# A change to a kernel

A Trainium2 kernel in Tile. Each change is traced through the code before it is run; then its result is given, and at the end why.

## The inputs

From the reference program:

~~~python
D_MODEL = 1024
BATCH = 1
SEQ = 1024
DEPTH = 1
HEAD_DIM = 64
HEADS_PER_GROUP = 8
DILATED_GROUPS = ((128, 1), (512, 4), (2048, 16))
N_ATTN_HEADS = HEADS_PER_GROUP * len(DILATED_GROUPS)
ATTN_QKV_WIDTH = N_ATTN_HEADS * HEAD_DIM
ATTN_OUT_WIDTH = HEADS_PER_GROUP * HEAD_DIM
N_FOURIER_GROUPS = 4
FOURIER_GROUP_DIM = 128
FOURIER_WIDTH = N_FOURIER_GROUPS * FOURIER_GROUP_DIM
D_FF = 4 * D_MODEL
NUM_BUCKETS = 32
REL_MAX_DISTANCE = 1024
Q_OFF = 0
K_OFF = Q_OFF + ATTN_QKV_WIDTH
V_OFF = K_OFF + ATTN_QKV_WIDTH
F_OFF = V_OFF + ATTN_QKV_WIDTH
GA_OFF = F_OFF + FOURIER_WIDTH
GF_OFF = GA_OFF + D_MODEL
IN_WIDTH = GF_OFF + D_MODEL
DEEPNORM_ALPHA = (2 * DEPTH) ** 0.25
DEEPNORM_BETA = (8 * DEPTH) ** -0.25
LN_EPS = 1e-5
NEG_INF = -1e30
kernel_name = "hybrid_fourier_dilated_attn_encoder"
_drawn_inputs = setup_inputs
def setup_inputs(seed: int = 0) -> dict:
    key = jax.random.key(seed)
    ks = jax.random.split(key, 16)
    f32 = jnp.float32
    nrm = lambda k, shape, scale: jax.random.normal(k, shape, f32) * scale
    return {
        "x": nrm(ks[0], (BATCH, SEQ, D_MODEL), 1.0),
        "rel_bias": nrm(ks[1], (NUM_BUCKETS, N_ATTN_HEADS), 0.1),
        "w_in": nrm(ks[2], (DEPTH, D_MODEL, IN_WIDTH), D_MODEL ** -0.5),
        "w_fourier_out": nrm(ks[3], (DEPTH, FOURIER_WIDTH, D_MODEL), DEEPNORM_BETA * FOURIER_WIDTH ** -0.5),
        "w_attn_out": nrm(ks[4], (DEPTH, ATTN_OUT_WIDTH, D_MODEL), DEEPNORM_BETA * ATTN_OUT_WIDTH ** -0.5),
        "w_out": nrm(ks[5], (DEPTH, D_MODEL, D_MODEL), DEEPNORM_BETA * D_MODEL ** -0.5),
        "ln1_g": 1.0 + nrm(ks[6], (DEPTH, D_MODEL), 0.02),
        "ln1_b": nrm(ks[7], (DEPTH, D_MODEL), 0.02),
        "w_up": nrm(ks[8], (DEPTH, D_MODEL, D_FF), D_MODEL ** -0.5),
        "b_up": nrm(ks[9], (DEPTH, D_FF), 0.02),
        "w_down": nrm(ks[10], (DEPTH, D_FF, D_MODEL), DEEPNORM_BETA * D_FF ** -0.5),
        "b_down": nrm(ks[11], (DEPTH, D_MODEL), 0.02),
        "ln2_g": 1.0 + nrm(ks[12], (DEPTH, D_MODEL), 0.02),
        "ln2_b": nrm(ks[13], (DEPTH, D_MODEL), 0.02),
    }
def setup_inputs(seed=0):
    import zlib
    import numpy as np
    out = dict(_drawn_inputs(seed))
    spreads = {}
    factors = {'rel_bias': 8.0,
     'w_attn_out': 3.436,
     'ln1_b': 2.766,
     'b_up': 4.658,
     'b_down': 3.946,
     'ln2_g': 2.889,
     'ln2_b': 2.747}
    for name, (base, spread) in spreads.items():
        noise = np.random.default_rng([zlib.crc32(name.encode()), seed]).standard_normal(out[name].shape)
        drawn = base * np.exp(spread * noise) if base else spread * noise
        out[name] = __import__('jax').numpy.asarray(drawn.astype(out[name].dtype))
    for name, factor in factors.items():
        out[name] = (out[name] * factor).astype(out[name].dtype)
    return out
~~~

## The kernel

This version passes the check below. Parts that the changes do not touch are left out, as marked.

~~~python
import math
from contextlib import ExitStack
import numpy as np
import concourse.bass as bass
import concourse.tile as tile
from concourse import mybir
from concourse.masks import make_identity
from concourse._compat import with_exitstack
F32 = mybir.dt.float32
F32R = mybir.dt.float32r
AF = mybir.ActivationFunctionType
ALU = mybir.AluOpType
D = 1024
NEG = -1e30
ALPHA = 2 ** 0.25
EPS = 1e-5
QK_SCALE = 0.125
NE = 1024
E_OFF = (0, 384, 768)
PB = {"mm": 3, "s": 2, "pt": 2, "o": 1}
BANKS = ("mm", "mm", "mm", "s", "s", "pt", "pt", "o")
@with_exitstack
def tile_hybrid_layer(ctx, tc, a, out):
    nc = tc.nc
    const = ctx.enter_context(tc.tile_pool(name="const", bufs=1))
    ring = ctx.enter_context(tc.tile_pool(name="ring", bufs=1))
    dram = ctx.enter_context(tc.tile_pool(name="dram", bufs=1, space=bass.MemoryType.DRAM))
    psum = ctx.enter_context(tc.tile_pool(name="psum", bufs=1, space=bass.MemoryType.PSUM))
    serial = [0]
    def nm(s):
        serial[0] += 1
        return f"{s}_{serial[0]}"
    def T(tag, bufs, cols):
        def make(shape, dt=F32, name=tag):
            assert math.prod(shape[1:]) <= cols, (tag, shape)
            return ring.tile(shape, dt, tag=tag, bufs=bufs, name=nm(name))
        return make
    U = T("U", 31, 1032)
    wr = T("wr", 3, 1028)
    wh = T("wh", 5, 1024)
    wl = T("wl", 5, 1024)
    half = T("S", 8, 512)
    tmp = T("PT", 6, 514)
    def ps(tag):
        return psum.tile([128, 512], F32, tag=tag, bufs=PB[tag], name=nm("p" + tag))
    def split(src, h, l):
        nc.scalar.copy(h, src)
        nc.vector.tensor_tensor(l, src, h.bitcast(F32), op=ALU.subtract)
    def weights(src, shape):
        r = wr(shape)
        nc.sync.dma_start(r, src)
        h, l = wh(shape, F32R), wl(shape, F32R)
        split(r, h, l)
        return h, l
    def mm3(o, lh, ll, rh, rl, first, last):
        nc.tensor.matmul(o, lh, rh, start=first, stop=False)
        nc.tensor.matmul(o, lh, rl, start=False, stop=False)
        nc.tensor.matmul(o, ll, rh, start=False, stop=last)
    zero = const.tile([128, 1], F32, name="zero")
    nc.vector.memset(zero, 0.0)
    eps = const.tile([128, 1], F32, name="eps")
    nc.vector.memset(eps, EPS)
    warm = const.tile([128, 1], F32, name="warm")
    nc.scalar.copy(warm, zero)
    ident = const.tile([128, 128], F32, name="ident")
    make_identity(nc, ident)
    xh, xl = [], []
    def v_cols(g, t):
        if g == 0:
            return slice(64 + 128 * t, 192 + 128 * t)
        if g == 1:
            r, b = divmod(t, 2)
            return slice(512 * b + r, 512 * b + r + 509, 4)
        return slice(t, t + 1017, 8)
    def v_lhs(g, t, k):
        if g == 0 and t == 7:
            return xeh[:, k, :], xel[:, k, :]
        c = v_cols(g, t)
        return xh[k][:, c], xl[k][:, c]
    def v_alloc():
        return [U([128, 2, 512], name="v") for _ in range(4)]
    V = {0: v_alloc()}
    xTk = a["xT"].rearrange("(k p) n -> p k n", p=128)
    accs = [ps(t) for t in BANKS]
    vw = {}
    for k in range(8):
        x = wr([128, 1024])
        xh.append(U([128, 1024], F32R, "xh"))
        xl.append(U([128, 1024], F32R, "xl"))
        if k == 0:
            w0 = tmp([128, 512]), tmp([128, 512])
            for c in range(2):
                s = slice(512 * c, 512 * c + 512)
                nc.sync.dma_start(x[:, s], a["xT"][0:128, s])
                nc.sync.dma_start(w0[c], a["wv"][0, 0, :, c])
                split(x[:, s], xh[0][:, s], xl[0][:, s])
                vw[c] = tmp([128, 512], F32R), tmp([128, 512], F32R)
                split(w0[c], *vw[c])
            xeh, xel = U([128, 8, 128], F32R, "xe"), U([128, 8, 128], F32R, "xe")
            xer = wr([128, 8, 128])
            nc.sync.dma_start(xer[:, :, 0:64], xTk[:, :, 960:1024])
            nc.sync.dma_start(xer[:, :, 64:128], xTk[:, :, 0:64])
            split(xer, xeh, xel)
        else:
            nc.sync.dma_start(x, a["xT"][128 * k:128 * k + 128])
            split(x, xh[k], xl[k])
            if k % 2 == 0:
                w = weights(a["wv"][0, k // 2], [128, 2, 512])
                for c in range(2):
                    vw[k + c] = w[0][:, c], w[1][:, c]
        for t in range(8):
            mm3(accs[t], *v_lhs(0, t, k), *vw[k], k == 0, k == 7)
    for t in range(8):
        (nc.vector.tensor_copy if t % 2 else nc.scalar.copy)(V[0][t // 2][:, t % 2], accs[t])
    def values(g):
        V[g] = v_alloc()
        w = [weights(a["wv"][g, u], [128, 2, 512]) for u in range(4)]
        for t in range(8):
            p = ps("mm")
            for k in range(8):
                mm3(p, *v_lhs(g, t, k), w[k // 2][0][:, k % 2], w[k // 2][1][:, k % 2], k == 0, k == 7)
            (nc.vector.tensor_copy if t % 2 else nc.scalar.copy)(V[g][t // 2][:, t % 2], p)
    bd = dram.tile([24, NE], F32, name="bd")
    chan = const.tile([128, 129], F32, name="chan")
    def bias_rows():
        nc.sync.dma_start(chan, a["chan"])
        rb = const.tile([33, 24], F32, name="rb")
        nc.vector.memset(rb[32:33], NEG)
        nc.sync.dma_start(rb[0:32], a["rel_bias"])
        e = wr([33, NE])
        nc.sync.dma_start(e, a["onehot"])
        rows = U([24, NE])
        for c in range(2):
            p = ps("pt")
            nc.tensor.matmul(p[0:24], rb, e[:, 512 * c:512 * c + 512], start=True, stop=True)
            nc.vector.tensor_copy(rows[:, 512 * c:512 * c + 512], p[0:24])
        nc.sync.dma_start(bd, rows)
    def bias_tile(g, hp):
        n = 128 if g == 2 else 256
        b = tmp([128, 2, 256], name="bias")
        for hh in range(2):
            off = bd.offset + (8 * g + 2 * hp + hh) * NE + E_OFF[g]
            nc.sync.dma_start(b[:, hh, :n], bass.AP(tensor=bd.tensor, offset=off, ap=[[1, 128], [1, n]]))
        return b
    od = dram.tile([3, 4, 128, 1024], F32, name="od")
    sd = dram.tile([3, 4, 4, 1024], F32, name="sd")
    def project(g, hp):
        qk = []
        for i in range(2):
            w = weights(a["wqk"][g, hp, i], [128, 8, 128])
            t = U([128, 1024], name="qk")
            for c in range(2):
                p = ps("mm")
                for k in range(8):
                    mm3(p, w[0][:, k], w[1][:, k], xh[k][:, 512 * c:512 * c + 512],
                        xl[k][:, 512 * c:512 * c + 512], k == 0, k == 7)
                if g == 0:
                    o, v = t[:, 512 * c:512 * c + 512], p
                elif g == 1:
                    o = t.rearrange("p (r j) -> p r j", r=4)[:, :, 128 * c:128 * c + 128]
                    v = p.rearrange("p (j r) -> p r j", r=4)
                else:
                    o = t.rearrange("p (a n) -> p a n", a=8)[:, :, 64 * c:64 * c + 64]
                    v = p.rearrange("p (n a) -> p a n", a=8)
                if i == 0:
                    nc.scalar.mul(o, v, QK_SCALE)
                else:
                    nc.scalar.copy(o, v)
# ... lines 169 to 183 left out
    def attention(g, hp, q, k, bias):
        st = const.tile([128, 2, 2, 8], F32, tag="st", bufs=2, name=nm("st"))
# ... lines 186 to 209 left out
        acc = {}
# ... lines 211 to 214 left out
                p = ps("pt")
# ... lines 216 to 269 left out
        p = ps("pt")
# ... lines 271 to 273 left out
        for kh in range(4):
# ... lines 275 to 282 left out
            else:
                nc.scalar.dma_start(dst.rearrange("(q a n) -> a q n", q=4, a=8),
                                    rows.rearrange("a (q n) -> a q n", q=4))
    def proj_half(w, c, tag="mm"):
        p = ps(tag)
        for k in range(8):
            mm3(p, w[0][:, k], w[1][:, k], xh[k][:, 512 * c:512 * c + 512], xl[k][:, 512 * c:512 * c + 512],
                k == 0, k == 7)
        return p
    def gates(name, d, make):
        w = weights(a[name][d], [128, 8, 128])
        g = []
        for c in range(2):
            p = proj_half(w, c)
            s = make([128, 512], name="gate")
            nc.scalar.activation(s, p, AF.Sigmoid)
            g.append(s)
        return g
    def fourier_weights(dh):
        wa, wb, we = (wr([128, 2, 512]) for _ in range(3))
# ... lines 303 to 306 left out
        nc.vector.tensor_tensor(we, wa, wb, op=ALU.add)
        nc.vector.tensor_tensor(wb, wa, wb, op=ALU.subtract)
        w4 = {}
        for key, src in (("e", we), ("o", wb)):
# ... lines 311 to 319 left out
    todo = [(g, hp) for g in range(3) for hp in range(4)]
    cur = project(0, 0)
    bias_rows()
    for i, (g, hp) in enumerate(todo):
        bias = bias_tile(g, hp)
# ... lines 325 to 332 left out
    ad = dram.tile([3, 8, 1024], F32, name="ad")
# ... lines 334 to 342 left out
        def token(t, g):
            return t.rearrange("p (r j) -> p j r", r=(1, 4, 8)[g])
        def group(t, g):
            return t.rearrange("p (j r) -> p j r", r=(1, 4, 8)[g])
# ... lines 347 to 392 left out
            p = ps(("pt", "s")[d % 2])
# ... lines 394 to 401 left out
    mid = ps("mm")
# ... lines 403 to 411 left out
    def table(name, i, n):
        r = wr([128, 2, n])
        nc.sync.dma_start(r, a[name][i])
        h, l = U([128, 2, n], F32R, name), U([128, 2, n], F32R, name)
        nc.scalar.copy(h, r)
        nc.gpsimd.tensor_tensor(l, r, h.bitcast(F32), op=ALU.subtract)
        tables[name].append((h, l))
    accs = [ps(t) for t in ("s", "s", "pt", "pt", "o", "mm", "mm", "mm")]
    for k in range(8):
# ... lines 421 to 431 left out
        for t in range(4):
            s = slice(128 * t, 128 * t + 128)
            mm3(accs[t][:, :260], eh[:, 0, s], el[:, 0, s], ch[:, :260], cl[:, :260], k == 0, k == 7)
        for t in range(4):
            s = slice(128 * t, 128 * t + 128)
            mm3(accs[4 + t][:, :256], eh[:, 1, s], el[:, 1, s], ch[:, 260:], cl[:, 260:], k == 0, k == 7)
        if k % 2:
            table(*(("cos", 0, 514), ("cos", 1, 514), ("sin", 0, 512), ("sin", 1, 512))[k // 2])
# ... lines 440 to 442 left out
    a4h = const.tile([128, 4, 4], F32R, name="a4h")
    a4l = const.tile([128, 4, 4], F32R, name="a4l")
    for t in range(4):
        split(accs[t][:, 4:260], abh[t // 2][:, t % 2, 0:256], abl[t // 2][:, t % 2, 0:256])
        split(accs[t][:, 0:4], a4h[:, t], a4l[:, t])
    for t in range(4):
        split(accs[4 + t][:, :256], abh[t // 2][:, t % 2, 256:512], abl[t // 2][:, t % 2, 256:512])
    CC = ((0, 258), (258, 514))
    pth, ptl = U([128, 2, 514], F32R, "pth"), U([128, 2, 514], F32R, "ptl")
    qth, qtl = U([128, 2, 512], F32R, "qth"), U([128, 2, 512], F32R, "qtl")
    p4 = tmp([128, 514], F32R, "p4")
    nc.vector.tensor_copy(p4, zero.to_broadcast([128, 514]))
    for m in range(3):
        M = 4 if m == 2 else 128
        for ci, (c0, c1) in enumerate(CC):
            p = ps(("mm", "s")[ci])[:M, :c1 - c0]
            for t in range(4):
                ms = slice(0, 4) if m == 2 else slice(4 + 128 * m, 132 + 128 * m)
                if m == 2:
                    lh, ll = a4h[:, t], a4l[:, t]
                else:
                    lh, ll = (v[t // 2][:, t % 2, 128 * m:128 * m + 128] for v in (abh, abl))
                mm3(p, lh, ll, cosh[t // 2][:, t % 2, c0:c1], cosl[t // 2][:, t % 2, c0:c1], t == 0, False)
            nc.tensor.matmul(p, mh5[:, ms], alt[:, c0:c1], start=False, stop=False)
            nc.tensor.matmul(p, ml5[:, ms], alt[:, c0:c1], start=False, stop=True)
            if m < 2:
                split(p, pth[:, m, c0:c1], ptl[:, m, c0:c1])
            else:
                nc.scalar.copy(p4[0:4, c0:c1], p)
                nc.scalar.copy(p4[64:68, c0:c1], p)
                nc.vector.tensor_tensor(p4[32:36, c0:c1], p, p4[0:4, c0:c1].bitcast(F32), op=ALU.subtract)
    for m in range(2):
        p = ps("pt")
        for t in range(4):
            lh, ll = (v[t // 2][:, t % 2, 256 + 128 * m:384 + 128 * m] for v in (abh, abl))
            mm3(p, lh, ll, sinh[t // 2][:, t % 2], sinl[t // 2][:, t % 2], t == 0, t == 3)
        split(p, qth[:, m], qtl[:, m])
    merged = []
    for d in range(8):
        if d == 1:
            group_weights()
        gate = gates("wgf", d, tmp) if d else gate_f0
        if d == 3:
            w4n = fourier_weights(1)
        if d % 4 == 0:
            w4, ws = w4n
        dc = slice(128 * (d % 4), 128 * (d % 4) + 128)
        yp = []
        for c0, c1 in CC:
            p = ps("s")[:, :c1 - c0]
            for m in range(2):
                mm3(p, w4["e"][0][:, m, dc], w4["e"][1][:, m, dc], pth[:, m, c0:c1], ptl[:, m, c0:c1], m == 0, False)
            nc.tensor.matmul(p, ws[0:68, dc], p4[0:68, c0:c1], start=False, stop=True)
            yp.append(p)
        p = ps("pt")
        for m in range(2):
            mm3(p, w4["o"][0][:, m, dc], w4["o"][1][:, m, dc], qth[:, m], qtl[:, m], m == 0, m == 1)
        yq = tmp([128, 512])
        nc.scalar.copy(yq, p)
        y = U([128, 1024], name="mg")
        nc.vector.tensor_tensor(y[:, 0:258], yp[0], yq[:, 0:258], op=ALU.subtract)
        nc.vector.tensor_tensor(y[:, 258:512], yp[1][:, 0:254], yq[:, 258:512], op=ALU.subtract)
        nc.vector.tensor_copy(y[:, 512:513], yp[1][:, 254:255])
        nc.vector.tensor_tensor(y[:, 1023:766:-1], yp[0][:, 1:258], yq[:, 1:258], op=ALU.add)
        nc.vector.tensor_tensor(y[:, 766:512:-1], yp[1][:, 0:254], yq[:, 258:512], op=ALU.add)
        for c in range(2):
            s = slice(512 * c, 512 * c + 512)
            nc.vector.tensor_tensor(y[:, s], y[:, s], gate[c], op=ALU.mult)
        merged.append(y)
        if d in (1, 3, 5):
            combine(d // 2)
    gate_a0 = gates("wga", 0, tmp)
    combine(3)
    def attn_out(d, gate):
        dc = slice(128 * (d % 2), 128 * (d % 2) + 128)
        for c in range(2):
            s = slice(512 * c, 512 * c + 512)
            p = ps("s")
            for hp in range(4):
                mm3(p, wo[0][:, hp, dc], wo[1][:, hp, dc], ath[hp][:, s], atl[hp, c], hp == 0, hp == 3)
            nc.vector.tensor_tensor(gate[c], gate[c], p, op=ALU.mult)
            nc.vector.tensor_tensor(merged[d][:, s], merged[d][:, s], gate[c], op=ALU.add)
    prev = None
    for d in range(8):
        g = gates("wga", d, tmp) if d else gate_a0
        if d:
            attn_out(d - 1, prev)
        if d % 2 == 0:
            wo = weights(a["wao"][d // 2], [128, 4, 256])
        prev = g
    attn_out(7, prev)
    mgh, mgl = {}, {}
    for c in range(2):
        for d in range(8):
            if d % 2 == 0:
                mgh[c, d // 2] = U([128, 2, 512], F32R, "mgh")
                mgl[c, d // 2] = U([128, 2, 512], F32R, "mgl")
            split(merged[d][:, 512 * c:512 * c + 512], mgh[c, d // 2][:, d % 2], mgl[c, d // 2][:, d % 2])
    def row(name):
        t = U([128, 1024], name=name)
        src = a[name]
        nc.sync.dma_start(t, bass.AP(tensor=src.tensor, offset=src.offset, ap=[[0, 128], [1, 1024]]))
        return t
    def norm_stats(z, halves=(0, 1), st=None):
        if st is None:
            st = const.tile([128, 2, 6], F32, tag="lnst", bufs=2, name=nm("lnst"))
        for i in halves:
            nc.vector.bn_stats(st[:, i], z[:, 512 * i:512 * i + 512])
        return st
    def norm_scale(st, also=None):
        q = const.tile([128, 6], F32, tag="lnq", bufs=2, name=nm("lnq"))
        nc.vector.bn_aggr(q[:, 0:2], st)
        v, r, t = q[:, 1:2], q[:, 2:3], q[:, 3:4]
        nc.scalar.activation(r, v, AF.Sqrt, bias=eps)
        nc.vector.tensor_scalar(q[:, 4:5], v, EPS, None, op0=ALU.add)
        v = q[:, 4:5]
        nc.vector.reciprocal(r, r)
        nc.vector.scalar_tensor_tensor(t, r, r, v, op0=ALU.mult, op1=ALU.mult)
        nc.vector.tensor_scalar(t, t, -0.5, 1.5, op0=ALU.mult, op1=ALU.add)
        nc.vector.tensor_tensor(r, r, t, op=ALU.mult)
        if also is None:
            return q[:, 0:1], r
        nc.vector.tensor_scalar(q[:, 5:6], r, also, None, op0=ALU.mult)
        return q[:, 0:1], r, q[:, 5:6]
    g1, b1, bdn = row("ln1_g"), row("ln1_b"), row("b_down")
    nc.vector.scalar_tensor_tensor(bdn, b1, ALPHA, bdn, op0=ALU.mult, op1=ALU.add)
    bup = const.tile([128, 32], F32, name="bup")
    nc.sync.dma_start(bup, a["b_up"])
    wup = {}
    acc = []
    h1h, h1l = {}, {}
    late = []
    def transposed(hf, t, h):
        tc_ = slice(128 * t, 128 * t + 128)
        for q in range(2):
            p = ps("s")
            for i in range(4):
                k = 4 * q + i
                nc.tensor.transpose(p[:, 128 * i:128 * i + 128], h[:, 128 * k:128 * k + 128], ident)
            for i in range(2):
                dp = 2 * q + i
                if t == 0:
                    h1h[hf, dp] = U([128, 2, 512], F32R, "h1h")
                    h1l[hf, dp] = U([128, 2, 512], F32R, "h1l")
                split(p[:, 256 * i:256 * i + 256].rearrange("p (d n) -> p d n", d=2),
                      h1h[hf, dp][:, :, tc_], h1l[hf, dp][:, :, tc_])
    for hf in range(2):
        zs = [U([128, 1024], name="z") for _ in range(4)]
        for c in range(2):
            s = slice(512 * c, 512 * c + 512)
            w = [weights(a["wout"][c, u], [128, 2, 512]) for u in range(4)]
            if hf and c:
                wup[0] = weights(a["wup"][0], [128, 8, 128])
            for t in range(4):
                p = ps("mm")
                tc_ = slice(128 * t, 128 * t + 128)
                xr = tmp([128, 512])
                nc.sync.dma_start(xr, a["xr"][512 * hf + 128 * t:512 * hf + 128 * t + 128, s])
                for k in range(8):
                    mm3(p, mgh[hf, k // 2][:, k % 2, tc_], mgl[hf, k // 2][:, k % 2, tc_],
                        w[k // 2][0][:, k % 2], w[k // 2][1][:, k % 2], k == 0, k == 7)
                if len(late) > 1 or late and c == 0:
                    transposed(*late.pop(0))
                nc.vector.scalar_tensor_tensor(zs[t][:, s], xr, ALPHA, p, op0=ALU.mult, op1=ALU.add)
                if hf and c and t == 3:
                    wup[1] = weights(a["wup"][1], [128, 8, 128])
                if c == 1:
                    h = U([128, 1024], name="h1")
                    mu, r, ra = norm_scale(norm_stats(zs[t]), ALPHA)
                    nc.vector.scalar_tensor_tensor(h, zs[t], mu, g1, op0=ALU.subtract, op1=ALU.mult)
                    ac = zs[t]
                    nc.scalar.mul(ac, h, ra)
                    if t < 3:
                        nc.scalar.mul(h, h, r)
                        nc.gpsimd.tensor_tensor(h, h, b1, op=ALU.add)
                    else:
                        nc.vector.scalar_tensor_tensor(h, h, r, b1, op0=ALU.mult, op1=ALU.add)
                    nc.gpsimd.tensor_tensor(ac, ac, bdn, op=ALU.add)
                    acc.append(ac)
                    late.append((hf, t, h))
    hid = {}
    def up(fs):
        w = {f: wup[f] if f in wup else weights(a["wup"][f], [128, 8, 128]) for f in fs}
        for f in fs:
            hid[f] = U([128, 1024], F32R, "hid"), []
        for c in range(2):
            while c and late:
                transposed(*late.pop(0))
            for f in fs:
                p = ps("mm")
                for k in range(8):
                    mm3(p, w[f][0][:, k], w[f][1][:, k], h1h[c, k // 2][:, k % 2], h1l[c, k // 2][:, k % 2],
                        k == 0, k == 7)
                r, q = tmp([128, 512]), tmp([128, 512])
                nc.scalar.activation(r, p, AF.Relu, bias=bup[:, f:f + 1])
                nc.vector.tensor_tensor(q, r, r, op=ALU.mult)
                l = half([128, 512], F32R, "hidl")
                split(q, hid[f][0][:, 512 * c:512 * c + 512], l)
                hid[f][1].append(l)
    def down(fs, after):
        w = [weights(a["wdn"][f], [128, 1024]) for f in fs]
        for t in range(8):
            for c in range(2):
                s = slice(512 * c, 512 * c + 512)
                p = ps(("s", "pt")[c])
                for i, f in enumerate(fs):
                    hh, ls = hid[f]
                    mm3(p, hh[:, 128 * t:128 * t + 128], ls[t // 4][:, 128 * (t % 4):128 * (t % 4) + 128],
                        w[i][0][:, s], w[i][1][:, s], i == 0, i == len(fs) - 1)
                nc.vector.tensor_tensor(acc[t][:, s], acc[t][:, s], p, op=ALU.add)
            after(t)
    groups = [range(f, f + 2) for f in range(0, 28, 2)] + [range(28, 32)]
    up(groups[0])
    for i, fs in enumerate(groups):
        if i + 1 < len(groups):
            for f in groups[i + 1][::2]:
                up((f, f + 1))
            down(fs, lambda t: None)
        else:
            g2, b2 = row("ln2_g"), row("ln2_b")
            def finish(t):
                z = acc[t]
                mu, r = norm_scale(norm_stats(z))
                for c in range(2):
                    s = slice(512 * c, 512 * c + 512)
                    nc.vector.scalar_tensor_tensor(z[:, s], z[:, s], mu, g2[:, s], op0=ALU.subtract, op1=ALU.mult)
                    if t < 7:
                        nc.scalar.mul(z[:, s], z[:, s], r)
                        nc.gpsimd.tensor_tensor(z[:, s], z[:, s], b2[:, s], op=ALU.add)
                    else:
                        nc.vector.scalar_tensor_tensor(z[:, s], z[:, s], r, b2[:, s], op0=ALU.mult, op1=ALU.add)
                    nc.sync.dma_start(out[128 * t:128 * t + 128, s], z[:, s])
            down(fs, finish)
def onehot():
    half_ = 16
    def bucket(rel):
        rel = np.asarray(rel)
        ret = np.where(rel > 0, half_, 0)
        n = np.abs(rel)
        f = np.maximum(n, 1).astype(np.float32)
        large = 8 + (np.log(f / 8) / math.log(1024 / 8) * (half_ - 8)).astype(np.int32)
        return (ret + np.where(n < 8, n, np.minimum(large, half_ - 1))).astype(np.int32)
    e = np.zeros((33, NE), np.float32)
    for g, dil in ((0, 1), (1, 4)):
        for i in range(384):
            dd = 191 - i
            e[bucket(dd * dil) if abs(dd) <= 64 else 32, E_OFF[g] + i] = 1
    for i in range(256):
        dd = 127 - i
        e[32 if dd % 2 else bucket(dd // 2 * 16), E_OFF[2] + i] = 1
    return e
def layouts(x, rel_bias, w_in, w_fourier_out, w_attn_out, w_out, ln1_g, ln1_b, w_up, b_up, w_down, b_down, ln2_g, ln2_b):
    c = lambda v: np.ascontiguousarray(v, dtype=np.float32)
    wi = np.asarray(w_in[0])
    a = {}
# ... lines 698 to 710 left out
    a["w64"] = c(w4[:, :, 64].transpose(2, 0, 1, 3).reshape(2, 4, 512))
    n = np.arange(512)[:, None]
    k = np.arange(514)[None, :]
    ang = 2 * np.pi * ((n * k) % 1024) / 1024
    cos = np.cos(ang) * (k < 513)
    a["cos"] = c(cos.reshape(2, 2, 128, 514).transpose(0, 2, 1, 3))
    a["sin"] = c(np.sin(ang[:, :512]).reshape(2, 2, 128, 512).transpose(0, 2, 1, 3))
    a["alt"] = c(np.where(k < 513, 1 - 2 * (k % 2), 0))
    ch = np.arange(128)[:, None]
    ac = 2 * np.pi * ((ch * np.arange(65)[None]) % 128) / 128
    a["chan"] = c(np.concatenate([np.cos(ac[:, 64:65]), np.cos(ac[:, :64]),
                                  np.sin(ac[:, :64])], 1) / math.sqrt(1024 * 128))
    a["wao"] = c(np.asarray(w_attn_out[0]).reshape(4, 128, 4, 256).transpose(2, 1, 0, 3))
    a["wout"] = c(np.asarray(w_out[0]).reshape(4, 2, 128, 2, 512).transpose(3, 0, 2, 1, 4))
    a["wup"] = c(np.asarray(w_up[0]).reshape(8, 128, 32, 128).transpose(2, 1, 0, 3))
    a["wdn"] = c(np.asarray(w_down[0]).reshape(32, 128, 1024))
    a["b_up"] = c(np.asarray(b_up[0]).reshape(32, 128).T)
    for name, v in (("ln1_g", ln1_g), ("ln1_b", ln1_b), ("b_down", b_down), ("ln2_g", ln2_g), ("ln2_b", ln2_b)):
        a[name] = c(v[0])
    return a
def kernel(**inputs):
    import concourse.bacc as _bacc
    import concourse.tile as _tile
    from concourse import mybir as _mybir
    from concourse.bass_utils import run_bass_kernel_spmd as _run
    nc = _bacc.Bacc("TRN2", target_bir_lowering=False, num_devices=1)
    arrays, aps = {}, {}
    for name, v in layouts(**inputs).items():
        arrays[f"in_{name}_dram"] = v
        aps[name] = nc.dram_tensor(f"in_{name}_dram", v.shape, _mybir.dt.from_np(v.dtype), kind="ExternalInput").ap()
    out = nc.dram_tensor("out_0_dram", (1024, 1024), F32, kind="ExternalOutput").ap()
    with _tile.TileContext(nc) as tc:
        tile_hybrid_layer(tc, aps, out)
    r = _run(nc, [arrays], core_ids=[0])
    return r.results[0]["out_0_dram"].reshape(1, 1024, 1024)
~~~

## The check

Each version is built for the chip and then run in the instruction-level simulator with its race detector on. The run must end, and the outputs must be finite and agree with the reference within bounds. A version can fail by a data race, a semaphore race, a deadlock, NaN or inf, wrong values, a read of memory that it has not written, or a refusal by the build. The simulator fills memory that was never written with NaN and refuses most reads of bytes that still belong to an earlier tile. Tile gives a tile its slot at its first write; tiles of one tag take their slots in the order in which the code first writes them, while other ready work may be reordered; a deadlock over slots is found when the kernel is built. The race detector takes semaphore waits and drains, with what follows from them, as order. Queue order serves between TensorE's matmuls and transposes, except in the row-tile case below; on another engine it does not order a compute instruction's write after an earlier compute instruction's read, whatever the distance. It also counts as data races, when nothing orders them, two engines on one PSUM bank and 32-partition quadrant, reads included; two matmuls from different row tiles of one tiling mode into one bank and quadrant; and two Pool instructions in which different Q7 cores both read or both write the same 16 partitions, the cores being counted from each operand's start partition. A wait on an engine's compute instruction covers its earlier compute instructions. Most reads of SBUF or PSUM bytes last written under another tensor's name are refused, padding included.

## Change 1, to the kernel above

~~~diff
--- before.py
+++ after.py
@@ -23,22 +23,22 @@
 def tile_hybrid_layer(ctx, tc, a, out):
     nc = tc.nc
     const = ctx.enter_context(tc.tile_pool(name="const", bufs=1))
-    ring = ctx.enter_context(tc.tile_pool(name="ring", bufs=1))
+    ring_scope = tc.tile_pool(name="ring", bufs=1)
+    pools = {"ring": ring_scope.__enter__()}
     dram = ctx.enter_context(tc.tile_pool(name="dram", bufs=1, space=bass.MemoryType.DRAM))
     psum = ctx.enter_context(tc.tile_pool(name="psum", bufs=1, space=bass.MemoryType.PSUM))
     serial = [0]
     def nm(s):
         serial[0] += 1
         return f"{s}_{serial[0]}"
-    def T(tag, bufs, cols):
+    def T(tag, bufs, cols, pool="ring"):
         def make(shape, dt=F32, name=tag):
             assert math.prod(shape[1:]) <= cols, (tag, shape)
-            return ring.tile(shape, dt, tag=tag, bufs=bufs, name=nm(name))
+            return pools[pool].tile(shape, dt, tag=tag, bufs=bufs, name=nm(name))
         return make
     U = T("U", 31, 1032)
     wr = T("wr", 3, 1028)
-    wh = T("wh", 5, 1024)
-    wl = T("wl", 5, 1024)
+    wh = wl = T("w", 10, 1024)
     half = T("S", 8, 512)
     tmp = T("PT", 6, 514)
     def ps(tag):
@@ -52,10 +52,10 @@
         h, l = wh(shape, F32R), wl(shape, F32R)
         split(r, h, l)
         return h, l
-    def mm3(o, lh, ll, rh, rl, first, last):
-        nc.tensor.matmul(o, lh, rh, start=first, stop=False)
-        nc.tensor.matmul(o, lh, rl, start=False, stop=False)
-        nc.tensor.matmul(o, ll, rh, start=False, stop=last)
+    def mm3(o, lh, ll, rh, rl, first, last, on=False):
+        nc.tensor.matmul(o, lh, rh, start=first, stop=False, skip_group_check=on)
+        nc.tensor.matmul(o, lh, rl, start=False, stop=False, skip_group_check=on)
+        nc.tensor.matmul(o, ll, rh, start=False, stop=last, skip_group_check=on)
     zero = const.tile([128, 1], F32, name="zero")
     nc.vector.memset(zero, 0.0)
     eps = const.tile([128, 1], F32, name="eps")
@@ -538,8 +538,8 @@
                 mgh[c, d // 2] = U([128, 2, 512], F32R, "mgh")
                 mgl[c, d // 2] = U([128, 2, 512], F32R, "mgl")
             split(merged[d][:, 512 * c:512 * c + 512], mgh[c, d // 2][:, d % 2], mgl[c, d // 2][:, d % 2])
-    def row(name):
-        t = U([128, 1024], name=name)
+    def row(name, make=U):
+        t = make([128, 1024], name=name)
         src = a[name]
         nc.sync.dma_start(t, bass.AP(tensor=src.tensor, offset=src.offset, ap=[[0, 128], [1, 1024]]))
         return t
@@ -568,10 +568,10 @@
     nc.vector.scalar_tensor_tensor(bdn, b1, ALPHA, bdn, op0=ALU.mult, op1=ALU.add)
     bup = const.tile([128, 32], F32, name="bup")
     nc.sync.dma_start(bup, a["b_up"])
-    wup = {}
-    acc = []
-    h1h, h1l = {}, {}
+    accd = dram.tile([8, 128, 1024], F32, name="accd")
     late = []
+    raw = {}
+    TB = {n: ([], []) for n in ("B11", "B21", "T2", "T3", "T4", "T1", "B22")}
     def transposed(hf, t, h):
         tc_ = slice(128 * t, 128 * t + 128)
         for q in range(2):
@@ -582,17 +582,73 @@
             for i in range(2):
                 dp = 2 * q + i
                 if t == 0:
-                    h1h[hf, dp] = U([128, 2, 512], F32R, "h1h")
-                    h1l[hf, dp] = U([128, 2, 512], F32R, "h1l")
-                split(p[:, 256 * i:256 * i + 256].rearrange("p (d n) -> p d n", d=2),
-                      h1h[hf, dp][:, :, tc_], h1l[hf, dp][:, :, tc_])
+                    raw[hf, dp] = U([128, 2, 512], name="h1t")
+                (nc.vector.tensor_copy if i else nc.scalar.copy)(
+                    raw[hf, dp][:, :, tc_], p[:, 256 * i:256 * i + 256].rearrange("p (d n) -> p d n", d=2))
+        if hf == 0 and t == 3:
+            for dp in range(4):
+                h_, l_ = U([128, 2, 512], F32R, "tb"), U([128, 2, 512], F32R, "tb")
+                split(raw[0, dp], h_, l_)
+                for v, x in zip(TB["B21" if dp // 2 else "B11"], (h_, l_)):
+                    v.append(x)
+        if hf == 1 and t % 2:
+            for i in range(2):
+                token_blocks(i, t // 2)
+    def token_blocks(i, e):
+        cs = slice(256 * e, 256 * e + 256)
+        b11, b21, b12, b22 = (raw[f, d][:, :, cs] for f, d in ((0, i), (0, 2 + i), (1, i), (1, 2 + i)))
+        sub = nc.vector.tensor_tensor
+        def put(name, src, eng=nc.vector):
+            if e == 0:
+                for v in TB[name]:
+                    v.append(U([128, 2, 512], F32R, "tb"))
+            h_, l_ = (v[i][:, :, cs] for v in TB[name])
+            nc.scalar.copy(h_, src)
+            eng.tensor_tensor(l_, src, h_.bitcast(F32), op=ALU.subtract)
+        t3 = tmp([128, 2, 256], name="t3")
+        nc.gpsimd.tensor_tensor(t3, b22, b12, op=ALU.subtract)
+        sub(b12, b12, b11, op=ALU.subtract)
+        sub(b11, b22, b12, op=ALU.subtract)
+        put("T2", b11)
+        put("T3", t3, nc.gpsimd)
+        sub(b21, b21, b11, op=ALU.subtract)
+        put("T4", b21)
+        put("T1", b12)
+        put("B22", b22, nc.gpsimd)
+    def weight_blocks(pair, out, which):
+        wa = wr([128, 1024], name="wup")
+        nc.sync.dma_start(wa, a["wup"][2 * pair].rearrange("p k c -> p (k c)"))
+        if which:
+            wb = wr([128, 1024], name="wup")
+            nc.sync.dma_start(wb, a["wup"][2 * pair + 1].rearrange("p k c -> p (k c)"))
+        def put(name, src):
+            t = out[name] = wh([128, 2, 512], F32R, "wb")
+            split(src, t[:, 0], t[:, 1])
+        pool = nc.gpsimd.tensor_tensor
+        a11, a12 = wa[:, :512], wa[:, 512:]
+        if which != 1:
+            put("A11", a11)
+            put("A12", a12)
+        if which == 0:
+            return
+        a21, a22 = wb[:, :512], wb[:, 512:]
+        s3 = tmp([128, 512], name="s3")
+        pool(s3, a11, a21, op=ALU.subtract)
+        pool(a21, a21, a22, op=ALU.add)
+        pool(a11, a21, a11, op=ALU.subtract)
+        put("S2", a11)
+        put("S1", a21)
+        put("S3", s3)
+        pool(a12, a12, a11, op=ALU.subtract)
+        put("S4", a12)
+        put("A22", a22)
+    START = 4
+    WB = [{} for _ in range(16)]
     for hf in range(2):
         zs = [U([128, 1024], name="z") for _ in range(4)]
         for c in range(2):
             s = slice(512 * c, 512 * c + 512)
             w = [weights(a["wout"][c, u], [128, 2, 512]) for u in range(4)]
-            if hf and c:
-                wup[0] = weights(a["wup"][0], [128, 8, 128])
             for t in range(4):
                 p = ps("mm")
                 tc_ = slice(128 * t, 128 * t + 128)
@@ -604,8 +660,9 @@
                 if len(late) > 1 or late and c == 0:
                     transposed(*late.pop(0))
                 nc.vector.scalar_tensor_tensor(zs[t][:, s], xr, ALPHA, p, op0=ALU.mult, op1=ALU.add)
-                if hf and c and t == 3:
-                    wup[1] = weights(a["wup"][1], [128, 8, 128])
+                if hf and c and t == 2:
+                    for x in range(START):
+                        weight_blocks(x, WB[x], 0)
                 if c == 1:
                     h = U([128, 1024], name="h1")
                     mu, r, ra = norm_scale(norm_stats(zs[t]), ALPHA)
@@ -618,61 +675,208 @@
                     else:
                         nc.vector.scalar_tensor_tensor(h, h, r, b1, op0=ALU.mult, op1=ALU.add)
                     nc.gpsimd.tensor_tensor(ac, ac, bdn, op=ALU.add)
-                    acc.append(ac)
+                    nc.sync.dma_start(accd[4 * hf + t], ac)
                     late.append((hf, t, h))
-    hid = {}
-    def up(fs):
-        w = {f: wup[f] if f in wup else weights(a["wup"][f], [128, 8, 128]) for f in fs}
-        for f in fs:
-            hid[f] = U([128, 1024], F32R, "hid"), []
+    def block_steps(pair):
+        w = WB[pair]
+        ba, bb = bup[:, 2 * pair:2 * pair + 1], bup[:, 2 * pair + 1:2 * pair + 2]
+        bank, part = {}, {}
+        def product(x, y, b, tag=None):
+            first = tag is not None
+            if first:
+                bank[b] = ps(tag)
+            for k in range(4):
+                ks = slice(128 * k, 128 * k + 128)
+                h_, l_ = (v[k // 2][:, k % 2] for v in TB[y])
+                mm3(bank[b], w[x][:, 0, ks], w[x][:, 1, ks], h_, l_, first and k == 0, k == 3, True)
+        def keep(name):
+            part[name] = tmp([128, 512], name="part")
+            nc.scalar.copy(part[name], bank["x"])
+        def done(name, src, bias):
+            r, q = tmp([128, 512]), half([128, 512], name="q")
+            nc.scalar.activation(r, src, AF.Relu, bias=bias)
+            nc.vector.tensor_tensor(q, r, r, op=ALU.mult)
+            return q
+        def joined(name, b):
+            t = part[name]
+            nc.vector.tensor_tensor(t, t, bank[b], op=ALU.add)
+            return t
+        pool = nc.gpsimd.tensor_tensor
+        q = {}
+        strassen = pair < PAIRS
+        def save(name, t):
+            if strassen:
+                nc.sync.dma_start(qd[pair, NAMES.index(name)], t)
+        def plain(i, c, t):
+            if not strassen:
+                nc.sync.dma_start(qp[2 * (pair - PAIRS) + i, :, 512 * c:512 * c + 512], t)
+        def step0():
+            product("A11", "B11", "x", "o" if pair == 3 else "mm")
+            keep("r1")
+            product("A12", "B21", "y", "pt")
+            q[11] = done("A11", joined("r1", "y"), ba)
+            save("A11", q[11])
+            plain(0, 0, q[11])
+        def step1():
+            product("S2", "T2", "x")
+            keep("r2")
+            product("S1", "T1", "z", "s")
+            product("S3", "T3", "x")
+            keep("r3")
+            q[22] = done("A22", joined("r3", "z"), bb)
+            save("A22", q[22])
+            plain(1, 1, q[22])
+        def step2():
+            product("S4", "B22", "z")
+            q[21] = done("A21", joined("r2", "z"), ba)
+            plain(0, 1, q[21])
+            if strassen:
+                s3 = half([128, 512], name="q")
+                pool(s3, q[11], q[21], op=ALU.subtract)
+                save("S3", s3)
+                pool(q[21], q[21], q[22], op=ALU.add)
+                save("S1", q[21])
+                pool(q[11], q[21], q[11], op=ALU.subtract)
+                save("S2", q[11])
+            product("A22", "T4", "x")
+            q[12] = done("A12", bank["x"], bb)
+            save("A12", q[12])
+            plain(1, 0, q[12])
+            if strassen:
+                s4 = half([128, 512], name="q")
+                pool(s4, q[12], q[11], op=ALU.subtract)
+                save("S4", s4)
+        return [step0, step1, step2]
+    NAMES = ("A11", "A12", "S2", "S3", "A22", "S1", "S4")
+    PAIRS = 14
+    qd = dram.tile([PAIRS, 7, 128, 512], F32, name="qd")
+    qp = dram.tile([32 - 2 * PAIRS, 128, 1024], F32, name="qp")
+    steps = [block_steps(x) for x in range(16)]
+    for x in range(START):
+        while x == 1 and late:
+            transposed(*late.pop(0))
+        steps[x][0]()
+    for x in range(16):
+        if x < START:
+            weight_blocks(x, WB[x], 1)
+        nxt = x + 1
+        if START <= nxt < 16:
+            weight_blocks(nxt, WB[nxt], 2)
+        steps[x][1]()
+        if START <= nxt < 16:
+            steps[nxt][0]()
+        steps[x][2]()
+        WB[x].clear()
+    ring_scope.__exit__(None, None, None)
+    pools["down"] = ctx.enter_context(tc.tile_pool(name="down", bufs=1, reuse_waits="tile"))
+    ac, ar, asp = (T(n, b, 1024, "down") for n, b in (("acc", 8), ("ar", 4), ("as", 10)))
+    br, bsp, bt, rows = (T(n, b, 1024, "down") for n, b in (("br", 12), ("bs", 10), ("bt", 2), ("row", 2)))
+    acc = []
+    for t in range(8):
+        acc.append(ac([128, 1024], name="acc"))
+        nc.sync.dma_start(acc[t], accd[t])
+    def a_block(name, pair):
+        r = ar([128, 2, 512])
+        nc.sync.dma_start(r, qd[pair:pair + 2, NAMES.index(name)].rearrange("b p n -> p b n"))
+        h_, l_ = asp([128, 2, 512], F32R), asp([128, 2, 512], F32R)
+        nc.scalar.copy(h_, r)
+        nc.gpsimd.tensor_tensor(l_, r, h_.bitcast(F32), op=ALU.subtract)
+        return h_, l_
+    def b_raw(pair):
+        r = {}
+        for i in range(2):
+            for c in range(2):
+                t = r[i, c] = br([128, 2, 512])
+                nc.sync.dma_start(t, a["wdn"][2 * pair + i:2 * pair + i + 3:2, :, 512 * c:512 * c + 512]
+                                  .rearrange("b p n -> p b n"))
+        return r
+    def b_split(src):
+        h_, l_ = bsp([128, 2, 512], F32R), bsp([128, 2, 512], F32R)
+        split(src, h_, l_)
+        return h_, l_
+    ORDER = (("A11", "B11"), ("A12", "B21"), ("S2", "T2"), ("S3", "T3"), ("A22", "T4"), ("S1", "T1"), ("S4", "B22"))
+    def b_block(name, r):
+        b11, b12, b21, b22 = r[0, 0], r[0, 1], r[1, 0], r[1, 1]
+        sub = nc.vector.tensor_tensor
+        if name == "B11":
+            return b_split(b11)
+        if name == "B21":
+            return b_split(b21)
+        if name == "T2":
+            t3 = r["t3"] = bt([128, 2, 512])
+            nc.gpsimd.tensor_tensor(t3, b22, b12, op=ALU.subtract)
+            sub(b11, t3, b11, op=ALU.add)
+            return b_split(b11)
+        if name == "T3":
+            return b_split(r["t3"])
+        if name == "T4":
+            sub(b21, b21, b11, op=ALU.subtract)
+            return b_split(b21)
+        if name == "T1":
+            sub(b12, b22, b11, op=ALU.subtract)
+            return b_split(b12)
+        return b_split(b22)
+    def add_up(p0, n):
+        r = [b_raw(p0 + d) for d in range(0, n, 2)]
+        def blocks(i):
+            x, y = ORDER[i]
+            return [a_block(x, p0 + d) for d in range(0, n, 2)], [b_block(y, v) for v in r]
+        bank = {}
+        chain, side = ("s", "s", "pt", "pt"), ("mm", "mm", "mm", "o")
+        def product(tags, new, lo, c, A, B):
+            for t in range(4):
+                if new:
+                    bank[tags, t] = ps(tags[t])
+                p = bank[tags, t]
+                ts = slice(128 * t, 128 * t + 128)
+                for d in range(n // 2):
+                    for e in range(2):
+                        mm3(p, A[d][0][:, e, ts], A[d][1][:, e, ts], B[d][0][:, e], B[d][1][:, e],
+                            new and d == e == 0, d == n // 2 - 1 and e == 1, True)
+                z = acc[t + lo][:, 512 * c:512 * c + 512]
+                nc.vector.tensor_tensor(z, z, p, op=ALU.add)
+        todo = ((chain, True, 0, 0), (side, True, 0, 0), (chain, False, 0, 1), (chain, False, 4, 1),
+                (chain, False, 4, 0), (side, True, 4, 1), (side, False, 0, 1))
+        nxt = blocks(0)
+        for i, how in enumerate(todo):
+            cur = nxt
+            if i < 6:
+                nxt = blocks(i + 1)
+            product(*how, *cur)
+    for p0, n in ((0, 4), (4, 4), (8, 4), (12, 2)):
+        add_up(p0, n)
+    g2, b2 = row("ln2_g", rows), row("ln2_b", rows)
+    def finish(t):
+        z = acc[t]
+        mu, r = norm_scale(norm_stats(z))
         for c in range(2):
-            while c and late:
-                transposed(*late.pop(0))
-            for f in fs:
-                p = ps("mm")
-                for k in range(8):
-                    mm3(p, w[f][0][:, k], w[f][1][:, k], h1h[c, k // 2][:, k % 2], h1l[c, k // 2][:, k % 2],
-                        k == 0, k == 7)
-                r, q = tmp([128, 512]), tmp([128, 512])
-                nc.scalar.activation(r, p, AF.Relu, bias=bup[:, f:f + 1])
-                nc.vector.tensor_tensor(q, r, r, op=ALU.mult)
-                l = half([128, 512], F32R, "hidl")
-                split(q, hid[f][0][:, 512 * c:512 * c + 512], l)
-                hid[f][1].append(l)
-    def down(fs, after):
-        w = [weights(a["wdn"][f], [128, 1024]) for f in fs]
-        for t in range(8):
-            for c in range(2):
-                s = slice(512 * c, 512 * c + 512)
-                p = ps(("s", "pt")[c])
-                for i, f in enumerate(fs):
-                    hh, ls = hid[f]
-                    mm3(p, hh[:, 128 * t:128 * t + 128], ls[t // 4][:, 128 * (t % 4):128 * (t % 4) + 128],
-                        w[i][0][:, s], w[i][1][:, s], i == 0, i == len(fs) - 1)
-                nc.vector.tensor_tensor(acc[t][:, s], acc[t][:, s], p, op=ALU.add)
-            after(t)
-    groups = [range(f, f + 2) for f in range(0, 28, 2)] + [range(28, 32)]
-    up(groups[0])
-    for i, fs in enumerate(groups):
-        if i + 1 < len(groups):
-            for f in groups[i + 1][::2]:
-                up((f, f + 1))
-            down(fs, lambda t: None)
-        else:
-            g2, b2 = row("ln2_g"), row("ln2_b")
-            def finish(t):
-                z = acc[t]
-                mu, r = norm_scale(norm_stats(z))
-                for c in range(2):
-                    s = slice(512 * c, 512 * c + 512)
-                    nc.vector.scalar_tensor_tensor(z[:, s], z[:, s], mu, g2[:, s], op0=ALU.subtract, op1=ALU.mult)
-                    if t < 7:
-                        nc.scalar.mul(z[:, s], z[:, s], r)
-                        nc.gpsimd.tensor_tensor(z[:, s], z[:, s], b2[:, s], op=ALU.add)
-                    else:
-                        nc.vector.scalar_tensor_tensor(z[:, s], z[:, s], r, b2[:, s], op0=ALU.mult, op1=ALU.add)
-                    nc.sync.dma_start(out[128 * t:128 * t + 128, s], z[:, s])
-            down(fs, finish)
+            s = slice(512 * c, 512 * c + 512)
+            nc.vector.scalar_tensor_tensor(z[:, s], z[:, s], mu, g2[:, s], op0=ALU.subtract, op1=ALU.mult)
+            if t < 7:
+                nc.scalar.mul(z[:, s], z[:, s], r)
+                nc.gpsimd.tensor_tensor(z[:, s], z[:, s], b2[:, s], op=ALU.add)
+            else:
+                nc.vector.scalar_tensor_tensor(z[:, s], z[:, s], r, b2[:, s], op0=ALU.mult, op1=ALU.add)
+            nc.sync.dma_start(out[128 * t:128 * t + 128, s], z[:, s])
+    rest = []
+    for f in range(2 * PAIRS, 32):
+        x, y = ar([128, 1024]), br([128, 1024])
+        nc.sync.dma_start(x, qp[f - 2 * PAIRS])
+        nc.sync.dma_start(y, a["wdn"][f])
+        v = [asp([128, 1024], F32R) for _ in range(2)] + [bsp([128, 1024], F32R) for _ in range(2)]
+        nc.scalar.copy(v[0], x)
+        nc.gpsimd.tensor_tensor(v[1], x, v[0].bitcast(F32), op=ALU.subtract)
+        split(y, v[2], v[3])
+        rest.append(v)
+    for t in range(8):
+        for c in range(2):
+            s = slice(512 * c, 512 * c + 512)
+            ts = slice(128 * t, 128 * t + 128)
+            p = ps(("s", "pt")[c])
+            for i, (xh_, xl_, yh_, yl_) in enumerate(rest):
+                mm3(p, xh_[:, ts], xl_[:, ts], yh_[:, s], yl_[:, s], i == 0, i == len(rest) - 1)
+            nc.vector.tensor_tensor(acc[t][:, s], acc[t][:, s], p, op=ALU.add)
+        finish(t)
 def onehot():
     half_ = 16
     def bucket(rel):
~~~

### Trace

1. The hunks in order.
 - Pools: `ring` is now entered by hand. `wh = wl = T("w", 10, 1024)` replaces two tags of 5 slots. `U = T("U", 31, 1032)` is unchanged.
 - `mm3` gains `skip_group_check`; `row` gains `make`.
 - `accd` (DRAM) receives the residual rows. `raw` and `TB` replace `h1h`/`h1l`, and their tiles come from `U`.
 - `transposed`, `token_blocks` and `weight_blocks` build Strassen-Winograd operands from tags U, PT, wr and w.
 - The wout loop starts `weight_blocks(x, WB[x], 0)` at hf=1, c=1, t=2.
 - `block_steps` uses banks mm/o, pt and s, tags PT and S, and DRAM `qd`/`qp`.
 - `ring` closes and pool `down` opens. `add_up`, `finish` and the `rest` loop write `acc` and `out`.

2. Algebra of the up product.
 - `token_blocks`: T3 = B22-B12, T1 = B12-B11 (in b12), T2 = B22-T1 (in b11), T4 = B21-T2 (in b21).
 - `weight_blocks`: S3 = A11-A21, S1 = A21+A22, S2 = S1-A11, S4 = A12-S2.
 - `block_steps`: x = P(A11,B11), and with y it gives C11. x plus S2T2 is kept as r2. x plus S3T3 is r3, and r3 + S1T1 = C22. r2 + S1T1 + S4B22 = C12. x + A22T4 = C21, the plus sign being right for T4 = B21-T2.
 - `ba` goes with C11 and C12, `bb` with C21 and C22, so the biases fit.
 - The hidden blocks named A21 (second tokens, first feature block) and A12 are consistent with the down product. The algebra closes.

3. Does accumulation into x survive the reads by `keep`? Only the first matmul of a bank has `first and k == 0`; later products have start=False. ScalarE reads do not alter the bits, and the Trainium skill's PSUM page says a matmul without `first_mm` adds where the bit is set and that a synchronised read in mid-group is allowed. Each x tile has a bank to itself, so no other group clears it. Closed.

4. Tag w, 10 slots. At hf=1, c=1 the wout weights hold 8. At t=2 the four `weight_blocks` of kind 0 ask for 8 more: two fit, six wait for wout matmuls of t=3. Those matmuls need an mm bank, which the evacuation of an earlier t frees, and do not need the new blocks. Steady state: pair x+1 asks for 7 while pair x holds S2, S1, S3, S4, A22. Three are free, A11 and A12 of x were freed by step0, and the last two need S2 and S1 of x, whose matmuls come first on TensorE in step1. The tags themselves close.

5. Tag U, 31 slots. Question: how many U tiles must be alive at once around `token_blocks`?
 - `raw[hf, dp] = U([128, 2, 512], name="h1t")`: two hf times four dp, 8 tiles.
 - At hf=0, t=3, `h_, l_ = U(...), U(...)` for each of four dp fills B11 and B21: 8 tiles.
 - In `put`, `if e == 0: for v in TB[name]: v.append(U([128, 2, 512], F32R, "tb"))`: two tiles (h and l) for each name and each i. Five names (T2, T3, T4, T1, B22), two i: 20 tiles.
 - All tb tiles are read later by `product`, up to pair 15, so 28 stay. U slots are never shared by two tiles; each tile is one slot.

6. May the raw tiles be given back before the 20 are taken? `token_blocks(i, e)` slices `raw` at `cs = slice(256 * e, 256 * e + 256)`. With e=0 only columns 0 to 255 are consumed. e=1 reads columns 256 to 511 of all four raw tiles of each i: `raw[0,i]`, `raw[0,2+i]`, `raw[1,i]`, `raw[1,2+i]`. Over i=0,1 that is all 8. So every raw tile lives until e=1, and all 20 allocations belong to e=0. Demand is 8 + 8 + 20 = 36 against 31.

7. Could the scheduler run e=1 for i=0 before e=0 for i=1? That would free four raw tiles. Run by hand, hf=1, c=1:
 - `late` was emptied in c=0: two tiles were left from hf=0, popped at t=0 and t=1.
 - c=1, t=0: nothing popped, (1,0) appended. t=1: length 1 and c is 1, so no pop; (1,1) appended.
 - t=2: (1,0) popped, which first writes `raw[1, *]`; (1,2) appended.
 - t=3: (1,1) popped. `t % 2` is 1, so `token_blocks(0, 0)` and `token_blocks(1, 0)` are written here, with all 20 tb tiles.
 - Only after that, in the same t=3 trip, `h = U([128, 1024], name="h1")` is first written for t=3.
 - e=1 comes from `transposed(1, 3, h)`, which needs this h.

8. Slots of a tag go in code order of first writes, so h of t=3 stands behind the 20 tb tiles. Before any of e=1, the live set contains 8 raw, 8 old tb and as many of the 20 as fit. Even with every other U tile gone, 31 - 16 = 15 fit and the sixteenth has no slot. In fact g1, b1 and bdn are also needed for t=3 (`mu, g1`, `b1`, `bdn`), so is `zs[3]`, and h of t=2 waits for its own transpose. That leaves fewer still.

9. Does any tile free itself meanwhile? The mgh/mgl tiles of hf=1 go after the wout matmuls of t=3, and zs[0] to zs[2] after their `accd` DMAs; both are already counted as gone. B11 and B21 are last read by step0 of pair 15, which needs T-block work long after. raw waits for e=1, e=1 waits for h of t=3, h of t=3 waits for the tb slots, and the tb slots wait for raw. The cycle is closed on every schedule, and no engine choice opens it.

10. Remaining places, briefly. Tag S, 8 slots: pair 0 wants q11 of four pairs, q22, q21, s3, q12 and s4, nine, but q22 and s3 are freed by their last readers first. PT: r2 lives across a few allocations among 6 slots. The `qd`/`qp` writes precede their reads by tracked dependencies. The pool `down` totals 8+4+10+12+10+2+2 = 48 tiles of 4 KiB, 192 KiB; adding const gives no certain overflow. GpSimd operands are all in SBUF, as the skill's PSUM rule requires.

11. Weighing. The Strassen algebra, PSUM accumulation, and the w and S slots close. Tag U needs 36 live tiles where 31 slots exist, and what would release the first raw tile stands behind the blocked allocations. Slot cycles are found when the kernel is built, so this comes before any run. The forecast is a deadlock over slots of tag U in `token_blocks`.

Verdict before the run: it deadlocks (chance of passing: 4 in 100).

### Result

The version deadlocked.

~~~text
DeadlockException: Deadlock detected!
Tile wup_1268_8002 (needed by I-8003, InstDMACopy from kernel.py::623) is waiting for a slot of tag 'wr' of pool 'ring' (bufs=3); all of that tag's slots are held by wup_1248_7885, wup_1249_7887, wup_1267_8000.
Tile tb_1210_7650 (needed by I-7652, InstTensorTensor from kernel.py::607) is waiting for a slot of tag 'U' of pool 'ring' (bufs=31); all of that tag's slots are held by b_down_1047_6791, h1t_1097_7087, h1t_1098_7089, h1t_1100_7096, h1t_1101_7098, h1t_1173_7514, h1t_1174_7516, h1t_1176_7523, h1t_1177_7525, ln1_b_1046_6789, ln1_g_1045_6787, tb_1136_7291, tb_1137_7292, tb_1138_7295, tb_1139_7296, tb_1140_7299, tb_1141_7300, tb_1142_7303, tb_1143_7304, tb_1198_7624, tb_1199_7625, tb_1200_7628, tb_1201_7629, tb_1202_7633, tb_1203_7634, tb_1204_7637, tb_1205_7638, tb_1206_7641, tb_1207_7642, tb_120 [cut]
Tile ppt_1245_7866 (needed by I-7867, InstMatmult from kernel.py::56) is waiting for a slot of tag 'pt' of pool 'psum' (bufs=2); all of that tag's slots are held by ppt_1235_7798, ppt_1240_7832.
If the tiles on a line above must be live at the same time, raise bufs= for their tag or give some of them another tag.
  line 946, in kernel: with _tile.TileContext(nc) as tc:
~~~

## Trying a fix

Steps 5 to 8 found this fault. The `U` line's waiting `tb_1210` is one of the 20 `token_blocks` tiles; eight `h1t` tiles are among its holders, and the list is cut. `wup_1268` and `ppt_1245` are blocked on tags `wr` and `pt`, behind the blocked Strassen work.

~~~diff
--- before.py
+++ after.py
@@ -592,19 +592,17 @@
                 for v, x in zip(TB["B21" if dp // 2 else "B11"], (h_, l_)):
                     v.append(x)
-        if hf == 1 and t % 2:
+        if hf == 1 and t == 3:
             for i in range(2):
-                token_blocks(i, t // 2)
-    def token_blocks(i, e):
-        cs = slice(256 * e, 256 * e + 256)
-        b11, b21, b12, b22 = (raw[f, d][:, :, cs] for f, d in ((0, i), (0, 2 + i), (1, i), (1, 2 + i)))
+                token_blocks(i)
+    def token_blocks(i):
+        b11, b21, b12, b22 = (raw[f, d] for f, d in ((0, i), (0, 2 + i), (1, i), (1, 2 + i)))
         sub = nc.vector.tensor_tensor
         def put(name, src, eng=nc.vector):
-            if e == 0:
-                for v in TB[name]:
-                    v.append(U([128, 2, 512], F32R, "tb"))
-            h_, l_ = (v[i][:, :, cs] for v in TB[name])
+            for v in TB[name]:
+                v.append(U([128, 2, 512], F32R, "tb"))
+            h_, l_ = (v[i] for v in TB[name])
             nc.scalar.copy(h_, src)
             eng.tensor_tensor(l_, src, h_.bitcast(F32), op=ALU.subtract)
-        t3 = tmp([128, 2, 256], name="t3")
+        t3 = U([128, 2, 512], name="t3")
         nc.gpsimd.tensor_tensor(t3, b22, b12, op=ALU.subtract)
         sub(b12, b12, b11, op=ALU.subtract)
~~~

Blocks are now built after the last transpose, one `i` at a time over all 512 columns. For `i == 1`, 4 raw and 18 `tb` tiles are live; with `t3` and each raw tile freed after its last put, the peak is 29 of 31. `h` of t=3 no longer stands behind them. Tags `w`, `PT` and `S` count out. The main risk is what the deadlock hid: the reuse of ring space by `down`, and the numeric bounds. Chance of passing: 77 in 100.

The patched version passed the check.

The build and the run confirm that the slots of `U` now suffice, and that no fault followed in the pool `down` or in the numeric bounds; the patched version was not run on a chip. The peak of 29 is a count, which no message prints. The patch cures the fault. It gives up building the e=0 half of these blocks ahead of the last transposes, and `t3` moves to a `U` slot.

## Why change 1 failed

The deciding rule, given under "The check", is that tiles of one tag are first written in code order, so a tile whose consumer frees others must stand before the first request that finds no slot without that release. Before the change `transposed` split straight into `h1h` and `h1l`. Those 16 long-lived tiles were asked for at t=0 of each half, and no staging tile held a slot until a later `h` had been transposed.

On a chip. The build stops while the instructions are being ordered, so no program exists and nothing reaches a chip.

The trace in hindsight. Steps 6 to 9 decided it.

One detail in step 8 is false: "h of t=2 waits for its own transpose" as a further holder. The list is in name order and has no h1_ tile before the h1t names, so that tile held no slot; its transpose had likely run already, needing no new U slot. The three row tiles and one last holder, likely `zs[3]`, explain why 11 new tb, not 15, found room.

Step 6's 20 + 8 + 8 = 36 recounts correctly. The patched version asks for the same 36 tiles and one `t3` per `i`, but lets each `i` free its raw tiles while its own blocks are taken, so they are never all live at once. Its build also settles the start-up and steady state of w in step 4, and the S and `down` space doubts of step 10.

To carry over. When a change makes long-lived tiles share a tag with the tile whose consumer frees others, list the tag's first writes in code order and where they do not all fit, check that the releasing tile stands before the first request that finds no free slot. A large total alone does not decide it.
